# A change to a kernel

A Trainium2 kernel in raw Bass. Each change is traced through the code before it is run; then its result is given, and at the end why.

## The inputs

From the reference program:

~~~python
D_MODEL = 2048
BATCH = 1
SEQ = 256
DEPTH = 1
S5_GROUP_CH = 16
S5_STATE = 64
S5_WIDTH = D_MODEL
S5_GROUPS = S5_WIDTH // S5_GROUP_CH
DT_MIN = 1e-3
DT_MAX = 1e-1
DN_QK_HEADS = 16
DN_V_HEADS = 32
DN_HEAD_DIM = 128
DN_KEY_WIDTH = DN_QK_HEADS * DN_HEAD_DIM
DN_VALUE_WIDTH = DN_V_HEADS * DN_HEAD_DIM
DN_CONV_CH = 2 * DN_KEY_WIDTH + DN_VALUE_WIDTH
DN_CONV = 4
DN_CHUNK = 64
N_EXPERTS = 32
TOP_K = 4
D_EXPERT = 512
SWIGLU_LIMIT = 7.0
SWIGLU_ALPHA = 1.702
MOE_BLOCK = 128
DEEPNORM_ALPHA = (2 * DEPTH) ** 0.25
DEEPNORM_BETA = (8 * DEPTH) ** -0.25
LN_EPS = 1e-5
RMS_EPS = 1e-6
L2_EPS = 1e-6
S5_MAX_REAL = -1e-4
OFF_S5 = 0
OFF_QKV = OFF_S5 + S5_WIDTH
OFF_Z = OFF_QKV + DN_CONV_CH
OFF_BETA = OFF_Z + DN_VALUE_WIDTH
OFF_DECAY = OFF_BETA + DN_V_HEADS
OFF_GATE_S5 = OFF_DECAY + DN_V_HEADS
OFF_GATE_DN = OFF_GATE_S5 + D_MODEL
IN_COLS = OFF_GATE_DN + D_MODEL
kernel_name = 'hybrid_s5_gdn_moe_deepnorm'
~~~

The reference program's inputs, by name, type and shape:

~~~text
x: float32 [1, 256, 2048]
w_in: float32 [1, 2048, 18496]
dn_conv_w: float32 [1, 8192, 4]
dn_a_log: float32 [1, 32]
dn_dt_bias: float32 [1, 32]
dn_norm_w: float32 [1, 128]
w_dn_out: float32 [1, 4096, 2048]
s5_lam_re: float32 [1, 128, 64]
s5_lam_im: float32 [1, 128, 64]
s5_log_dt: float32 [1, 128]
s5_b_re: float32 [1, 128, 64, 16]
s5_b_im: float32 [1, 128, 64, 16]
s5_c_re: float32 [1, 128, 16, 64]
s5_c_im: float32 [1, 128, 16, 64]
s5_d: float32 [1, 128, 16]
w_glu_a: float32 [1, 2048, 2048]
w_glu_b: float32 [1, 2048, 2048]
w_mix_out: float32 [1, 2048, 2048]
ln1_g: float32 [1, 2048]
ln1_b: float32 [1, 2048]
w_router: float32 [1, 2048, 32]
b_router: float32 [1, 32]
w_gate: float32 [1, 32, 2048, 512]
b_gate: float32 [1, 32, 512]
w_up: float32 [1, 32, 2048, 512]
b_up: float32 [1, 32, 512]
w_down: float32 [1, 32, 512, 2048]
b_down: float32 [1, 32, 2048]
ln2_g: float32 [1, 2048]
ln2_b: float32 [1, 2048]
~~~

## The kernel

This version passes the check below. Parts that the changes do not touch are left out, as marked.

~~~python
import math
from contextlib import ExitStack
import concourse.bass as bass
from concourse import mybir
ALU = mybir.AluOpType
ACT = mybir.ActivationFunctionType
F32 = mybir.dt.float32
I32 = mybir.dt.int32
AX_X = mybir.AxisListType.X
P = 128
T = 256
MT = T // P
D = 2048
KD = D // P
SC = 256
RING = 3
H_V, H_QK = 32, 16
GROUPS = 8
GV, GQ = H_V // GROUPS, H_QK // GROUPS
LEVELS = 7
OFF_Q = 2048
OFF_K = OFF_Q + H_QK * P
OFF_V = OFF_K + H_QK * P
OFF_Z = OFF_V + H_V * P
OFF_BD = OFF_Z + H_V * P
OFF_GS5 = OFF_BD + 2 * H_V
OFF_GDN = OFF_GS5 + D
STEPS = 64
NCH = T // STEPS
NJ = 64
N_E, TOP_K, F_E = 32, 4, 512
KF = F_E // P
ALPHA = 2.0 ** 0.25
LIMIT, SW_ALPHA = 7.0, 1.702
LN_EPS, RMS_EPS, L2_EPS = 1e-5, 1e-6, 1e-6
TWO_PI = 2.0 * math.pi
TWO_PI_HI = 6.28125
TWO_PI_LO = TWO_PI - TWO_PI_HI
PI_SAFE = 3.1415925
S_GROUP = 0
S_U = S_GROUP + 6 * GROUPS
S_DN = S_U + 8
S_GLU = S_DN + 24
S_MIX = S_GLU + 24
U_USE = 2 * GROUPS
DN_USE = U_USE + 3
GLU_USE = DN_USE + 8
GS5_USE = U_USE + 2
MIX_USE = (GLU_USE + 8, GLU_USE + 8, GS5_USE + 8)
def build(nc, x, w_in, conv_w, a_log, dt_bias, norm_w, w_dn, lam_re, lam_im, log_dt, b_re, b_im, c_re, c_im,
          d_skip, w_glu_a, w_glu_b, w_mix, ln1_g, ln1_b, w_router, b_router, w_gate, b_gate, w_up, b_up,
          w_down, b_down, ln2_g, ln2_b, out):
    ds = bass.ds
    with ExitStack() as ctx:
        def sb(name, shape, dt=F32):
            return ctx.enter_context(nc.sbuf_tensor(name, shape, dt))
        def sem(name):
            return ctx.enter_context(nc.semaphore(name))
        ps = [ctx.enter_context(nc.psum_tensor(f"bank{i}", [P, 512], F32)) for i in range(8)]
        ident = sb("ident", [P, P])
        masks = sb("masks", [P, 8 * P])
        upper = masks[:, 0:P]
        ones = sb("ones", [P, P])
# ... lines 64 to 84 left out
        ARENA = 51000
        arena = sb("arena", [P, ARENA])
        def at(off, *dims):
            n = 1
            for d in dims:
                n *= d
            assert off + n <= ARENA, (off, dims)
            v = arena[:, off:off + n]
            if len(dims) == 1:
                return v
            names = "abcde"[:len(dims)]
            return v.rearrange(f"p ({' '.join(names)}) -> p {' '.join(names)}",
                               **{names[i]: dims[i] for i in range(1, len(dims))})
        ring = at(0, RING, KD, SC)
        XT = 12288
        xT = at(XT, KD, T)
        OT = 16384
        oT = at(OT, H_V, T)
        SH = 24576
# ... lines 104 to 116 left out
        R = at(SH + 7936, GV, P)
# ... lines 118 to 131 left out
        SS = at(SS0, STEPS + 1, 2, NJ)
        BT0 = SS0 + (STEPS + 1) * 2 * NJ
        BT = at(BT0, 2, KD, P)
        CT = at(BT0 + 4096, 2, KD, P)
        MG = BT0 + 8192
        mg = at(MG, KD, T)
        TM = MG + 4096
        Arr = at(TM, 2, NJ)
        Aim = at(TM + 128, 2, NJ)
        m1 = at(TM + 256, 2, NJ)
        m2 = at(TM + 384, 2, NJ)
# ... lines 143 to 154 left out
        h1 = at(SH, MT, D)
        acc = at(SH + 4096, MT, D)
        lnrow = at(XT, 2, D)
        h1T = at(XT, KD, T)
        GW = at(SH + 8192, KD, F_E)
        UW = at(SH + 16384, KD, F_E)
        DW = at(OT, KF, D)
# ... lines 162 to 166 left out
        brow = at(6144, 2, F_E)
        wr = at(7168, KD, N_E)
        ln2row = at(8192, 2, D)
        rt = at(TM, 8, MT, N_E)
        wt = rt[:, 0]
        rm = sb("rm", [P, 8, MT])
        wtT = at(TM + 512, T)[0:N_E]
        const_ready = sem("const_ready")
        load_free, scan_begun = sem("load_free"), sem("scan_begun")
        pro_loaded = sem("pro_loaded")
        slot_loaded = [sem(f"slot{i}_loaded") for i in range(RING)]
        bank_ready = [sem(f"bank{i}_ready") for i in range(3)]
        bank_taken = [sem(f"bank{i}_taken") for i in range(3)]
        xt_ready, xt_taken = sem("xt_ready"), sem("xt_taken")
        bd_ready, glog_ready, gcum_ready, prologue_done = (sem("bd_ready"), sem("glog_ready"), sem("gcum_ready"),
                                                           sem("prologue_done"))
        sp_in, sp_done, kd_in, kd_out = sem("sp_in"), sem("sp_done"), sem("kd_in"), sem("kd_out")
        s5_dve, s5_act, ln_act, rev_ready = sem("s5_dve"), sem("s5_act"), sem("ln_act"), sem("rev_ready")
# ... lines 185 to 198 left out
        s5_loaded, s5_tr, s5_trc, s5_step = sem("s5_loaded"), sem("s5_tr"), sem("s5_trc"), sem("s5_step")
        uch_ready = sem("uch_ready")
        bu_ready, bu_taken, chunk_filled, scan_done = (sem("bu_ready"), sem("bu_taken"), sem("chunk_filled"),
                                                       sem("scan_done"))
        y_ready, y_taken, gd_ready, merged_ready = sem("y_ready"), sem("y_taken"), sem("gd_ready"), sem("merged_ready")
        gelu_done = sem("gelu_done")
        glu_ready, glu_used = sem("glu_ready"), sem("glu_used")
        x_loaded, ln_loaded, ln_step = sem("x_loaded"), sem("ln_loaded"), sem("ln_step")
        h1_ready, ht_ready, ht_taken, logit_ready, wt_ready, wtt_ready, wtt_taken = (
            sem("h1_ready"), sem("ht_ready"), sem("ht_taken"), sem("logit_ready"), sem("wt_ready"),
            sem("wtt_ready"), sem("wtt_taken"))
        rt_loaded, rexp_in, rexp_out = sem("rt_loaded"), sem("rexp_in"), sem("rexp_out")
        bd2_ready, acc0_ready = sem("bd2_ready"), sem("acc0_ready")
        gw_loaded, uw_loaded, dw_loaded, brow_loaded = (sem("gw_loaded"), sem("uw_loaded"), sem("dw_loaded"),
                                                        sem("brow_loaded"))
        gate_done, gate_taken, up_done, up_taken = sem("gate_done"), sem("gate_taken"), sem("up_done"), sem("up_taken")
        sig_ready, hb_ready = sem("sig_ready"), sem("hb_ready")
        htr_ready, htr_taken = sem("htr_ready"), sem("htr_taken")
        dn_ready = [sem(f"down_bank{i}_ready") for i in range(2)]
        dn_taken = [sem(f"down_bank{i}_taken") for i in range(2)]
        ln2_loaded, out_ready, out_done = sem("ln2_loaded"), sem("out_ready"), sem("out_done")
        def in_rows(w):
            return w.rearrange("(p k) n -> p k n", k=KD)
        def tile_rows(w):
            return w.rearrange("(k p) n -> p k n", p=P)
        block = ctx.enter_context(nc.Block())
        @block.sync
        def _(sp):
# ... lines 227 to 231 left out
            sp.dma_start(normw, norm_w.rearrange("(p o) -> p o", o=1)).then_inc(pro_loaded, 16)
            def load_slot(buf, src, bank, taken):
                sp.wait_ge(bank_taken[bank], taken)
                sp.sem_inc(load_free, 1)
                sp.dma_start(ring[:, buf], src).then_inc(slot_loaded[buf], 16)
# ... lines 237 to 248 left out
            for c, cc in enumerate((c_re, c_im)):
                sp.dma_start(craw[:, c], cc.rearrange("(k a) q n -> (a q) k n", k=KD)).then_inc(s5_loaded, 16)
            sp.dma_start(dsk, d_skip.rearrange("(k a) q -> (a q) k", k=KD), allow_slow_non_contiguous=True).then_inc(s5_loaded, 16)
            with sp.Fori(0, 2) as q:
                for r in range(3):
# ... lines 254 to 266 left out
            sp.wait_ge(phase_done[2], 4)
            sp.dma_start(h1, x[0].rearrange("(m p) d -> p m d", p=P)).then_inc(x_loaded, 16)
            sp.dma_start(lnrow[:, 0], ln1_g.partition_broadcast(P)).then_inc(ln_loaded, 16)
            sp.dma_start(lnrow[:, 1], ln1_b.partition_broadcast(P)).then_inc(ln_loaded, 16)
            for r in range(1, 2):
                load_slot((S_MIX + r) % RING, tile_rows(w_mix[:, SC * r:SC * r + SC]), r, MIX_USE[r] + 1)
            with sp.Fori(0, 2) as q:
                for r in range(2, 5):
                    load_slot((S_MIX + r) % RING, tile_rows(w_mix[:, ds(768 * q + SC * r, SC)]), r % 3,
                              MIX_USE[r % 3] + r // 3 + 1 + q)
            def load_gate(e):
                sp.dma_start(GW.rearrange("p k n -> p (k n)"),
                             w_gate[ds(e, 1)].rearrange("o (p k) n -> p (o k n)", k=KD)).then_inc(gw_loaded, 16)
            def load_up(e):
                sp.dma_start(brow[:, 0], b_gate[ds(e, 1)].rearrange("o n -> (o n)").partition_broadcast(P)).then_inc(brow_loaded, 16)
                sp.dma_start(brow[:, 1], b_up[ds(e, 1)].rearrange("o n -> (o n)").partition_broadcast(P)).then_inc(brow_loaded, 16)
                sp.dma_start(UW.rearrange("p k n -> p (k n)"),
                             w_up[ds(e, 1)].rearrange("o (p k) n -> p (o k n)", k=KD)).then_inc(uw_loaded, 16)
            def load_down(e):
                sp.dma_start(DW.rearrange("p k n -> p (k n)"),
                             w_down[ds(e, 1)].rearrange("o (p k) n -> p (o k n)", k=KF)).then_inc(dw_loaded, 16)
            load_gate(0)
            sp.wait_ge(phase_done[3], 4)
            sp.dma_start(wr, w_router.rearrange("(p k) e -> p k e", k=KD)).then_inc(rt_loaded, 16)
            sp.dma_start(rt[:, 7, 0], b_router.partition_broadcast(P)).then_inc(rt_loaded, 16)
            sp.dma_start(rt[:, 7, 1], b_router.partition_broadcast(P)).then_inc(rt_loaded, 16)
            sp.dma_start(bdn[0:N_E, :], b_down).then_inc(rt_loaded, 16)
            load_up(0)
            sp.dma_start(ln2row[:, 0], ln2_g.partition_broadcast(P)).then_inc(ln2_loaded, 16)
            sp.dma_start(ln2row[:, 1], ln2_b.partition_broadcast(P)).then_inc(ln2_loaded, 16)
            with sp.Fori(0, N_E - 1) as e:
                sp.wait_ge(gate_done, e + 1)
                sp.sem_inc(load_free, 1)
                load_gate(e + 1)
                sp.wait_ge(dn_taken[1], 4 * e + 1)
                sp.sem_inc(load_free, 1)
                load_down(e)
                sp.wait_ge(up_taken, 2 * e + 2)
                sp.sem_inc(load_free, 1)
                load_up(e + 1)
            sp.wait_ge(dn_taken[1], 4 * N_E - 3)
            load_down(N_E - 1)
            for m in range(MT):
                sp.wait_ge(out_ready, m + 1)
                sp.dma_start(out[0, m * P:m * P + P, :], h1[:, m]).then_inc(out_done, 16)
            sp.wait_ge(out_done, 32)
        @block.gpsimd
        def _(pool):
# ... lines 315 to 349 left out
            pool.drain()
            g.tensor_scalar(halfmask[:, 0:1], halfmask[:, 1:2], -1.0, 1.0, ALU.mult, ALU.add).then_inc(const_ready, 1)
            with pool.Fori(0, GROUPS) as gi:
                for c in range(2):
# ... lines 354 to 374 left out
                g.tensor_tensor(qd.rearrange("p (b r) d -> p b r d", r=2),
                                qkT[:, 0, :, P:T].unsqueeze(2).to_broadcast([P, GQ, 2, P]),
                                Eg.rearrange("p (b r) d -> p b r d", r=2), ALU.mult)
                pool.drain()
                pool.sem_inc(aux_ready, 1)
            pool.sem_inc(phase_done[0], 1)
            pool.wait_ge(s5_step, 4)
            g.memset(SS[:, 0], 0.0)
            pool.drain()
            with pool.Fori(0, NCH) as ch:
                pool.wait_ge(chunk_filled, ch + 1)
                pool.sem_inc(scan_begun, 1)
                with pool.Fori(0, STEPS) as t:
                    prev = SS[:, ds(t, 1)].rearrange("p o c j -> p (o c) j")
                    cur = SS[:, ds(t + 1, 1)].rearrange("p o c j -> p (o c) j")
                    g.tensor_tensor(m1, Arr, prev, ALU.mult)
                    g.tensor_tensor(m2[:, 0], Aim[:, 0], SS[:, ds(t, 1), 1].rearrange("p o j -> p (o j)"), ALU.mult)
                    g.tensor_tensor(m2[:, 1], Aim[:, 1], SS[:, ds(t, 1), 0].rearrange("p o j -> p (o j)"), ALU.mult)
                    pool.drain()
                    g.tensor_tensor(m1, m1, m2, ALU.add)
                    pool.drain()
                    g.tensor_tensor(cur, cur, m1, ALU.add)
                    pool.drain()
                g.tensor_copy(SS[:, 0], SS[:, STEPS])
                pool.drain()
                pool.sem_inc(scan_done, 1)
            for i in (1, 2, 3):
                pool.sem_inc(phase_done[i], 1)
            pool.wait_ge(phase_done[2], 4)
            g.iota(rt[:, 4], pattern=[[0, MT], [-1, N_E]], base=N_E, channel_multiplier=0,
                   allow_small_or_imprecise_dtypes=True).then_inc(rev_ready, 1)
        @block.tensor
        def _(pe):
            mm, tr = nc.tensor.matmul, nc.tensor.transpose
            pe.wait_ge(pro_loaded, 96)
            pe.wait_ge(const_ready, 1)
            for i in range(8):
# ... lines 412 to 423 left out
            mm(ps[0][:, 0:64], upper, gl2, start=True, stop=True)
            mm(ps[0][:, 64:96], ones[:, :], glog[:, 0], start=True, stop=True).then_inc(gcum_ready, 1)
            pe.wait_ge(prologue_done, 1)
            def project(arrived, buf, bank, use, rhs):
                pe.wait_ge(slot_loaded[buf], arrived)
                pe.wait_ge(bank_taken[bank], use + 1)
                for ct in range(2):
                    for k in range(KD):
                        last = mm(ps[bank][:, ct * T:ct * T + T], ring[:, buf, k, ct * P:ct * P + P], rhs[:, k, :],
                                  start=k == 0, stop=k == KD - 1)
                last.then_inc(bank_ready[bank], 1)
            with pe.Fori(0, GROUPS) as g:
                for r in range(4):
# ... lines 437 to 452 left out
                for c in range(2):
                    pe.wait_ge(gu_ready, 2 * g + c + 1)
                    mm(ps[3 + 2 * c][:, :], ones[:, :], gU[:, c].rearrange("p a t -> p (a t)"),
                       start=True, stop=True).then_inc(gb_ready, 1)
                    for i in range(2):
                        for b in range(GQ):
# ... lines 459 to 510 left out
            def u_slot(s_div, r, use):
                project(16 * (s_div + 1), (S_U + r) % RING, r % 3, use, xT)
# ... lines 513 to 535 left out
            with pe.Fori(0, NCH) as ch:
# ... lines 537 to 547 left out
                for h in range(2):
                    project(16 * ((S_DN // RING + 1) + 2 * ch + h), S_DN % RING, 0, DN_USE + 2 * ch + h, xT)
                    pe.wait_ge(bank_taken[1], DN_USE + 2 * ch + h + 1)
                    for half in range(2):
                        buf = (S_DN + 1 + half) % RING
                        pe.wait_ge(slot_loaded[buf], 16 * ((S_DN + 1 + half) // RING + 1 + 2 * ch + h))
                        for ct in range(2):
                            for k in range(KD):
# ... lines 556 to 558 left out
                    last.then_inc(bank_ready[1], 1)
                pe.wait_ge(scan_done, ch + 1)
                pe.wait_ge(y_taken, ch + 1)
                for k in range(KD):
                    for i in range(4):
# ... lines 564 to 576 left out
            def mix_slot(s16, r, use):
                buf, bank = (S_MIX + r) % RING, 3 + r % 3
                pe.wait_ge(slot_loaded[buf], s16)
                pe.wait_ge(bank_taken[r % 3], use)
                for m in range(MT):
                    for k in range(KD):
                        last = mm(ps[bank][:, m * SC:m * SC + SC], mg[:, k, m * P:m * P + P], ring[:, buf, k, :],
                                  start=k == 0, stop=k == KD - 1)
                last.then_inc(bank_ready[r % 3], 1)
# ... lines 586 to 609 left out
            for m in range(MT):
                for n in range(4):
                    last = mm(ps[(2 + 4 * m + n) % 8][:, :], wtT[:, m * P:m * P + P], bdn[0:N_E, n * 512:n * 512 + 512],
                              start=True, stop=True)
            last.then_inc(bd2_ready, 1)
            pe.wait_ge(acc0_ready, 1)
            def gate(e):
                pe.wait_ge(gw_loaded, 16 * e + 16)
                pe.wait_ge(gate_taken, e + 1)
                for m in range(MT):
                    for k in range(KD):
                        last = mm(ps[m][:, :], h1T[:, k, m * P:m * P + P], GW[:, k, :], start=k == 0, stop=k == KD - 1)
                last.then_inc(gate_done, 1)
            def up(e):
                pe.wait_ge(uw_loaded, 16 * e + 16)
                for m in range(MT):
                    for k in range(KD):
                        last = mm(ps[2 + m][:, :], h1T[:, k, m * P:m * P + P], UW[:, k, :],
                                  start=k == 0, stop=k == KD - 1)
                last.then_inc(up_done, 1)
            def down(e):
                pe.wait_ge(hb_ready, e + 1)
                for m in range(MT):
                    for k in range(KF):
                        last = tr(ps[4 + m][:, k * P:k * P + P], hb[:, m, k::KF], ident[:, :])
                last.then_inc(htr_ready, 1)
                pe.wait_ge(htr_taken, e + 1)
                pe.wait_ge(dw_loaded, 16 * e + 16)
                for n in range(8):
                    pe.wait_ge(dn_taken[n % 2], 4 * e + n // 2 + 1)
                    for k in range(KF):
                        last = mm(ps[6 + n % 2][:, :], hT[:, k, (n // 4) * P:(n // 4) * P + P],
                                  DW[:, k, (n % 4) * 512:(n % 4) * 512 + 512], start=k == 0, stop=k == KF - 1)
                    last.then_inc(dn_ready[n % 2], 1)
            gate(0)
            up(0)
            with pe.Fori(1, N_E) as e:
                gate(e)
                down(e - 1)
                up(e)
            down(N_E - 1)
        @block.scalar
        def _(act):
            A = nc.scalar.activation
            for i in range(0, 8, 2):
                act.wait_ge(xt_ready, i + 1)
                nc.scalar.copy(xT[:, 2 * i:2 * i + 2, :], ps[i][:, :].rearrange("p (k t) -> p k t", k=2)).then_inc(xt_taken, 1)
            act.wait_ge(bd_ready, 1)
            bd = ps[0][:, 0:128].rearrange("p (m c) -> p m c", m=2)
# ... lines 659 to 671 left out
            with act.Fori(0, GROUPS) as g:
# ... lines 673 to 684 left out
                A(rn[:, 0:512], rn[:, 0:512], ACT.Exp, scale=-0.5, bias=lnq)
                A(rn[:, 512:1024], rn[:, 512:1024], ACT.Exp, scale=-0.5).then_inc(rn_ready, 1)
                act.wait_ge(tok_ready, g + 1)
                for c in range(2):
# ... lines 689 to 699 left out
                act.wait_ge(apply_pe, 6 * g + 2)
                nc.scalar.copy(Sst, ps[4][:, :].rearrange("p (a d) -> p a d", a=GV)).then_inc(apply_act, 1)
                act.wait_ge(apply_pe, 6 * g + 3)
                nc.scalar.copy(oT[:, ds(GV * g, GV), 0:P], ps[7][:, :].rearrange("p (a t) -> p a t", a=GV)).then_inc(apply_act, 1)
                act.wait_ge(apply_pe, 6 * g + 6)
                nc.scalar.copy(oT[:, ds(GV * g, GV), P:T], ps[6][:, :].rearrange("p (a t) -> p a t", a=GV)).then_inc(apply_act, 1)
                act.drain()
                A(sq.rearrange("p (a t) -> p a t", a=GV), oT[:, ds(GV * g, GV), :], ACT.Square).then_inc(osq_ready, 1)
# ... lines 708 to 710 left out
                act.drain()
                A(rn, rn, ACT.Exp, scale=-0.5).then_inc(orn_ready, 1)
            act.sem_inc(phase_done[0], 1)
            act.wait_ge(phase_done[0], 4)
            def take_u(bank, use, k):
                act.wait_ge(bank_ready[bank], use + 1)
                nc.scalar.copy(uT[:, k, :], ps[bank][:, :].rearrange("p (k t) -> p k t", k=2)).then_inc(bank_taken[bank], 1)
# ... lines 718 to 732 left out
            for n in range(0, 16):
# ... lines 734 to 736 left out
                if n >= 12:
                    A(dst, src, ACT.Copy, scale=-1.0).then_inc(s5_trc, 1)
                else:
                    nc.scalar.copy(dst, src).then_inc(s5_trc, 1)
            act.sem_inc(bu_taken, 1)
            view = SS[:, 1:STEPS + 1].rearrange("p t c (h k i) -> p h c i k t", h=2, i=4)
            with act.Fori(0, NCH) as ch:
                for c in range(2):
                    for kh in range(2):
                        act.wait_ge(bu_ready, 4 * ch + 2 * c + kh + 1)
                        for i in range(4):
                            nc.scalar.copy(view[:, kh, c, i], ps[4 + i][:, :].rearrange("p (k t) -> p k t", k=8))
# ... lines 749 to 751 left out
                for h in range(2):
                    act.wait_ge(bank_ready[0], DN_USE + 1 + 2 * ch + h)
                    act.wait_ge(merged_ready, 2 * ch + h + 1)
                    A(gdt, ps[0][:, :], ACT.Sigmoid)
                    act.drain()
                    act.sem_inc(bank_taken[0], 1)
                    act.sem_inc(gd_ready, 1)
            act.sem_inc(phase_done[1], 1)
            act.wait_ge(y_taken, NCH + 1)
            for i in range(4):
                last = A(uT[:, 4 * i:4 * i + 4], uT[:, 4 * i:4 * i + 4], ACT.Gelu_apprx_tanh)
            act.drain()
            act.sem_inc(gelu_done, 1)
            with act.Fori(0, 8) as c:
                act.wait_ge(glu_used, c + 1)
                act.wait_ge(bank_ready[1], GLU_USE + c + 1)
                A(ta, ps[1][:, :], ACT.Sigmoid).then_inc(bank_taken[1], 1)
                act.wait_ge(bank_ready[2], GS5_USE + 1 + c)
                A(tb, ps[2][:, :], ACT.Sigmoid).then_inc(bank_taken[2], 1)
                act.drain()
                act.sem_inc(glu_ready, 1)
# ... lines 773 to 782 left out
            for i in range(0, 8, 2):
                act.wait_ge(ht_ready, i + 1)
                nc.scalar.copy(h1T[:, 2 * i:2 * i + 2, :], ps[i][:, :].rearrange("p (k t) -> p k t", k=2)).then_inc(ht_taken, 1)
            for r in range(TOP_K):
                act.wait_ge(rexp_in, r + 1)
                A(rm[:, 4 + r], rm[:, 4 + r], ACT.Exp).then_inc(rexp_out, 1)
            def hidden(e):
                act.wait_ge(gate_taken, e + 2)
                A(sg, gb, ACT.Sigmoid, scale=SW_ALPHA).then_inc(sig_ready, 1)
            def turn(e):
                act.wait_ge(htr_ready, e + 1)
                for m in range(MT):
                    last = nc.scalar.copy(hT[:, :, m * P:m * P + P], ps[4 + m][:, :].rearrange("p (k t) -> p k t", k=KF))
                last.then_inc(htr_taken, 1)
            hidden(0)
            with act.Fori(1, N_E) as e:
                hidden(e)
                turn(e - 1)
            turn(N_E - 1)
            for m in range(MT):
                act.wait_ge(ln_step, MT + m + 1)
                v = stats[:, 50:51]
                A(v, v, ACT.Ln, bias=eps_ln)
                act.drain()
                A(v, v, ACT.Exp, scale=-0.5)
# ... lines 808 to 810 left out
        def _(dve):
            V = nc.vector
# ... lines 813 to 897 left out
                def by_head(v, width):
                    return v.unsqueeze(2).to_broadcast([P, GV, width])
# ... lines 900 to 993 left out
            for c in range(2):
                for g2 in range(2):
                    V.tensor_scalar(cwide[:, c, :, g2, :], craw[:, c], halfmask[:, g2:g2 + 1], None, ALU.mult)
            dve.drain()
            dve.sem_inc(s5_step, 1)
            dve.wait_ge(s5_trc, 16)
            dve.sem_inc(s5_step, 1)
            dve.sem_inc(y_taken, 1)
            dve.sem_inc(merged_ready, 1)
            with dve.Fori(0, NCH) as ch:
                V.tensor_copy(uch, uT[:, :, ds(STEPS * ch, STEPS)]).then_inc(uch_ready, 1)
                for h in range(2):
                    dve.wait_ge(bank_ready[1], DN_USE + 1 + 2 * ch + h)
                    dve.wait_ge(gd_ready, 2 * ch + h + 1)
                    V.tensor_tensor(mg[:, ds(4 * ch + 2 * h, 2), :], ps[1][:, :].rearrange("p (k t) -> p k t", k=2),
                                    gdt.rearrange("p (k t) -> p k t", k=2), ALU.mult)
                    dve.drain()
                    dve.sem_inc(bank_taken[1], 1)
                    dve.sem_inc(merged_ready, 1)
                dve.wait_ge(y_ready, ch + 1)
                for kh in range(2):
                    uv = uT[:, kh * 8:kh * 8 + 8, ds(STEPS * ch, STEPS)]
# ... lines 1016 to 1037 left out
            def take_mix(r, use, cols):
                dve.wait_ge(bank_ready[r % 3], use)
                hv = h1[:, :, cols]
                V.scalar_tensor_tensor(out=hv, in0=hv, scalar=ALPHA, in1=ps[3 + r % 3][:, :].rearrange("p (m n) -> p m n", m=2),
                                       op0=ALU.mult, op1=ALU.add)
                dve.drain()
                dve.sem_inc(bank_taken[r % 3], 1)
# ... lines 1045 to 1069 left out
                dve.wait_ge(ht_ready, i + 1)
                V.tensor_copy(h1T[:, 2 * i:2 * i + 2, :], ps[i][:, :].rearrange("p (k t) -> p k t", k=2)).then_inc(ht_taken, 1)
            lg, eq, oh, rev = rt[:, 1], rt[:, 2], rt[:, 3], rt[:, 4]
            dve.wait_ge(rt_loaded, 64)
            dve.wait_ge(logit_ready, 1)
            V.tensor_tensor(lg, ps[0][:, 0:MT * N_E].rearrange("p (m e) -> p m e", m=MT), rt[:, 7], ALU.add)
            V.memset(wt, 0.0)
            dve.wait_ge(rev_ready, 1)
            dve.drain()
            def wide(v):
                return v.unsqueeze(2).to_broadcast([P, MT, N_E])
            for r in range(TOP_K):
                V.tensor_reduce(rm[:, r], lg, AX_X, ALU.max)
                dve.drain()
# ... lines 1084 to 1088 left out
                dve.drain()
                V.tensor_reduce(rt[:, 5, :, 0:1].rearrange("p m o -> p (m o)"), eq, AX_X, ALU.max)
                dve.drain()
                V.tensor_tensor(oh, eq, rt[:, 5, :, 0:1].to_broadcast([P, MT, N_E]), ALU.is_equal)
                dve.drain()
                V.scalar_tensor_tensor(out=lg, in0=oh, scalar=-3.0e38, in1=lg, op0=ALU.mult, op1=ALU.add)
                dve.wait_ge(rexp_out, r + 1)
                V.tensor_tensor(oh, oh, wide(rm[:, 4 + r]), ALU.mult)
                dve.drain()
                V.tensor_tensor(wt, wt, oh, ALU.add)
                dve.drain()
            V.tensor_reduce(rm[:, 0], wt, AX_X, ALU.add)
            dve.drain()
            V.reciprocal(rm[:, 1], rm[:, 0])
# ... lines 1103 to 1106 left out
            dve.wait_ge(wtt_ready, 1)
            V.tensor_copy(wtT[:, :], ps[1][0:N_E, 0:T]).then_inc(wtt_taken, 1)
            dve.wait_ge(bd2_ready, 1)
            for m in range(MT):
                for n in range(4):
                    V.tensor_copy(acc[:, m, n * 512:n * 512 + 512], ps[(2 + 4 * m + n) % 8][:, :])
            dve.drain()
            dve.sem_inc(acc0_ready, 1)
            dve.sem_inc(gate_taken, 1)
            for b in range(2):
                dve.sem_inc(dn_taken[b], 1)
            def take_gate(e):
                dve.wait_ge(gate_done, e + 1)
                dve.wait_ge(brow_loaded, 32 * e + 32)
                for m in range(MT):
                    V.tensor_tensor(gb[:, m], ps[m][:, :], brow[:, 0], ALU.add)
                dve.drain()
                V.tensor_scalar(gb, gb, LIMIT, None, ALU.min)
                dve.drain()
                dve.sem_inc(gate_taken, 1)
            def take_up(e):
                dve.wait_ge(up_done, e + 1)
                for m in range(MT):
                    V.tensor_tensor(hb[:, m], ps[2 + m][:, :], brow[:, 1], ALU.add)
                dve.drain()
                dve.sem_inc(up_taken, 2)
                V.tensor_scalar(hb, hb, LIMIT, -LIMIT, ALU.min, ALU.max)
                dve.drain()
                V.scalar_tensor_tensor(out=hb, in0=hb, scalar=1.0, in1=gb, op0=ALU.add, op1=ALU.mult)
                dve.drain()
                dve.wait_ge(sig_ready, e + 1)
                for m in range(MT):
                    wcol = wt[:, m, ds(e, 1)] if not isinstance(e, int) else wt[:, m, e:e + 1]
                    V.scalar_tensor_tensor(out=hb[:, m], in0=hb[:, m], scalar=wcol, in1=sg[:, m],
                                           op0=ALU.mult, op1=ALU.mult)
                dve.drain()
                dve.sem_inc(hb_ready, 1)
            def add_down(e):
                for n in range(8):
                    av = acc[:, n // 4, (n % 4) * 512:(n % 4) * 512 + 512]
                    dve.wait_ge(dn_ready[n % 2], 4 * e + n // 2 + 1)
                    V.tensor_tensor(av, av, ps[6 + n % 2][:, :], ALU.add).then_inc(dn_taken[n % 2], 1)
            take_gate(0)
            take_up(0)
            with dve.Fori(1, N_E) as e:
                take_gate(e)
                add_down(e - 1)
                take_up(e)
            add_down(N_E - 1)
            dve.wait_ge(ln2_loaded, 32)
            dve.drain()
            for m in range(MT):
                V.scalar_tensor_tensor(out=h1[:, m], in0=h1[:, m], scalar=ALPHA, in1=acc[:, m], op0=ALU.mult, op1=ALU.add)
                dve.drain()
                norm(m, ln2row, MT + m)
                dve.sem_inc(out_ready, 1)
_INS = ['x', 'w_in', 'dn_conv_w', 'dn_a_log', 'dn_dt_bias', 'dn_norm_w', 'w_dn_out', 's5_lam_re', 's5_lam_im',
# ... lines 1164 to 1166 left out
def kernel(**inputs):
# ... lines 1168 to 1173 left out
    for name in _INS:
        a = _np.ascontiguousarray(inputs[name])
        arrays[f"in_{name}_dram"] = a
        ap = nc.dram_tensor(f"in_{name}_dram", a.shape, _mybir.dt.from_np(a.dtype), kind="ExternalInput").ap()
        args.append(ap if name == 'x' else ap[0])
    o = nc.dram_tensor("out_0_dram", (1, T, D), F32, kind="ExternalOutput").ap()
# ... lines 1180 to 1183 left out
~~~

## The check

Each version is built for the chip and then run in the instruction-level simulator with its race detector on. The run must end, and the outputs must be finite and agree with the reference within bounds. A version can fail by a data race, a semaphore race, a deadlock, NaN or inf, wrong values, a read of memory that it has not written, or a refusal by the build. The simulator fills memory that was never written with NaN and refuses most reads of bytes that still belong to an earlier tile. The race detector takes semaphore waits and drains, with what follows from them, as order. Queue order serves between TensorE's matmuls and transposes, except in the row-tile case below; on another engine it does not order a compute instruction's write after an earlier compute instruction's read, whatever the distance. It also counts as data races, when nothing orders them, two engines on one PSUM bank and 32-partition quadrant, reads included; two matmuls from different row tiles of one tiling mode into one bank and quadrant; and two Pool instructions in which different Q7 cores both read or both write the same 16 partitions, the cores being counted from each operand's start partition. A wait on an engine's compute instruction covers its earlier compute instructions. Most reads of SBUF or PSUM bytes last written under another tensor's name are refused, padding included.

## Change 1, to the kernel above

~~~diff
--- before.py
+++ after.py
@@ -31,6 +31,7 @@
 N_E, TOP_K, F_E = 32, 4, 512
 KF = F_E // P
 ALPHA = 2.0 ** 0.25
+CAP = 64
 LIMIT, SW_ALPHA = 7.0, 1.702
 LN_EPS, RMS_EPS, L2_EPS = 1e-5, 1e-6, 1e-6
 TWO_PI = 2.0 * math.pi
@@ -171,6 +172,17 @@
         wt = rt[:, 0]
         rm = sb("rm", [P, 8, MT])
         wtT = at(TM + 512, T)[0:N_E]
+        xg = at(2048, KD, CAP)
+        sgb = at(3072, F_E)
+        ssg = at(3584, F_E)
+        shb = at(4096, F_E)
+        shT = at(4608, KF, CAP)
+        pwT = at(4864, T)
+        ysb = at(0, D)
+        Psel = at(TM + 768, MT, CAP)
+        Pw = at(TM + 768 + MT * CAP, MT, CAP)
+        slots1 = at(TM + 768 + 2 * MT * CAP, CAP)
+        flag = sb("flag", [P, 1], I32)
         const_ready = sem("const_ready")
         load_free, scan_begun = sem("load_free"), sem("scan_begun")
         pro_loaded = sem("pro_loaded")
@@ -203,6 +215,11 @@
         y_ready, y_taken, gd_ready, merged_ready = sem("y_ready"), sem("y_taken"), sem("gd_ready"), sem("merged_ready")
         gelu_done = sem("gelu_done")
         glu_ready, glu_used = sem("glu_ready"), sem("glu_used")
+        sel_ready, pos_ready, flag_ready, upper_ready = (sem("sel_ready"), sem("pos_ready"), sem("flag_ready"),
+                                                         sem("upper_ready"))
+        p_built, xg_done, xg_taken, y_copied, sc_done, sc_taken, sdn_done = (
+            sem("p_built"), sem("xg_done"), sem("xg_taken"), sem("y_copied"), sem("sc_done"), sem("sc_taken"),
+            sem("sdn_done"))
         x_loaded, ln_loaded, ln_step = sem("x_loaded"), sem("ln_loaded"), sem("ln_step")
         h1_ready, ht_ready, ht_taken, logit_ready, wt_ready, wtt_ready, wtt_taken = (
             sem("h1_ready"), sem("ht_ready"), sem("ht_taken"), sem("logit_ready"), sem("wt_ready"),
@@ -294,18 +311,34 @@
             load_up(0)
             sp.dma_start(ln2row[:, 0], ln2_g.partition_broadcast(P)).then_inc(ln2_loaded, 16)
             sp.dma_start(ln2row[:, 1], ln2_b.partition_broadcast(P)).then_inc(ln2_loaded, 16)
-            with sp.Fori(0, N_E - 1) as e:
-                sp.wait_ge(gate_done, e + 1)
-                sp.sem_inc(load_free, 1)
-                load_gate(e + 1)
-                sp.wait_ge(dn_taken[1], 4 * e + 1)
-                sp.sem_inc(load_free, 1)
-                load_down(e)
-                sp.wait_ge(up_taken, 2 * e + 2)
-                sp.sem_inc(load_free, 1)
-                load_up(e + 1)
-            sp.wait_ge(dn_taken[1], 4 * N_E - 3)
-            load_down(N_E - 1)
+            sp.wait_ge(flag_ready, 1)
+            over = sp.value_load(flag[0:1, 0:1], min_val=0, max_val=1)
+            with sp.If(over < 1):
+                with sp.Fori(0, N_E - 1) as e:
+                    sp.wait_ge(gate_done, e + 1)
+                    sp.sem_inc(load_free, 1)
+                    load_gate(e + 1)
+                    sp.wait_ge(y_copied, 4 * e + 2)
+                    sp.sem_inc(load_free, 1)
+                    load_down(e)
+                    sp.wait_ge(up_taken, 2 * e + 2)
+                    sp.sem_inc(load_free, 1)
+                    load_up(e + 1)
+                sp.wait_ge(y_copied, 4 * N_E - 2)
+                load_down(N_E - 1)
+            with sp.If(over > 0):
+                with sp.Fori(0, N_E - 1) as e:
+                    sp.wait_ge(gate_done, e + 1)
+                    sp.sem_inc(load_free, 1)
+                    load_gate(e + 1)
+                    sp.wait_ge(dn_taken[1], 4 * e + 1)
+                    sp.sem_inc(load_free, 1)
+                    load_down(e)
+                    sp.wait_ge(up_taken, 2 * e + 2)
+                    sp.sem_inc(load_free, 1)
+                    load_up(e + 1)
+                sp.wait_ge(dn_taken[1], 4 * N_E - 3)
+                load_down(N_E - 1)
             for m in range(MT):
                 sp.wait_ge(out_ready, m + 1)
                 sp.dma_start(out[0, m * P:m * P + P, :], h1[:, m]).then_inc(out_done, 16)
@@ -378,31 +411,18 @@
                 pool.drain()
                 pool.sem_inc(aux_ready, 1)
             pool.sem_inc(phase_done[0], 1)
-            pool.wait_ge(s5_step, 4)
-            g.memset(SS[:, 0], 0.0)
-            pool.drain()
-            with pool.Fori(0, NCH) as ch:
-                pool.wait_ge(chunk_filled, ch + 1)
-                pool.sem_inc(scan_begun, 1)
-                with pool.Fori(0, STEPS) as t:
-                    prev = SS[:, ds(t, 1)].rearrange("p o c j -> p (o c) j")
-                    cur = SS[:, ds(t + 1, 1)].rearrange("p o c j -> p (o c) j")
-                    g.tensor_tensor(m1, Arr, prev, ALU.mult)
-                    g.tensor_tensor(m2[:, 0], Aim[:, 0], SS[:, ds(t, 1), 1].rearrange("p o j -> p (o j)"), ALU.mult)
-                    g.tensor_tensor(m2[:, 1], Aim[:, 1], SS[:, ds(t, 1), 0].rearrange("p o j -> p (o j)"), ALU.mult)
-                    pool.drain()
-                    g.tensor_tensor(m1, m1, m2, ALU.add)
-                    pool.drain()
-                    g.tensor_tensor(cur, cur, m1, ALU.add)
-                    pool.drain()
-                g.tensor_copy(SS[:, 0], SS[:, STEPS])
-                pool.drain()
-                pool.sem_inc(scan_done, 1)
             for i in (1, 2, 3):
                 pool.sem_inc(phase_done[i], 1)
             pool.wait_ge(phase_done[2], 4)
             g.iota(rt[:, 4], pattern=[[0, MT], [-1, N_E]], base=N_E, channel_multiplier=0,
-                   allow_small_or_imprecise_dtypes=True).then_inc(rev_ready, 1)
+                   allow_small_or_imprecise_dtypes=True)
+            g.iota(slots1, pattern=[[1, CAP]], base=1, channel_multiplier=0, allow_small_or_imprecise_dtypes=True)
+            g.memset(upper, 1.0)
+            pool.drain()
+            g.affine_select(out=upper, in_=upper, compare_op=ALU.is_ge, fill=0.0, base=0,
+                            pattern=[[1, P]], channel_multiplier=-1)
+            pool.drain()
+            pool.sem_inc(rev_ready, 1)
         @block.tensor
         def _(pe):
             mm, tr = nc.tensor.matmul, nc.tensor.transpose
@@ -613,6 +633,12 @@
                               start=True, stop=True)
             last.then_inc(bd2_ready, 1)
             pe.wait_ge(acc0_ready, 1)
+            sel = rt[:, 6]
+            mm(ps[2][:, 0:N_E], upper, sel[:, 0], start=True, stop=True)
+            mm(ps[2][:, N_E:2 * N_E], ones[:, :], sel[:, 0], start=True, stop=False)
+            mm(ps[2][:, N_E:2 * N_E], upper, sel[:, 1], start=False, stop=True)
+            mm(ps[2][:, 2 * N_E:3 * N_E], ones[:, :], sel[:, 0], start=True, stop=False)
+            mm(ps[2][:, 2 * N_E:3 * N_E], ones[:, :], sel[:, 1], start=False, stop=True).then_inc(pos_ready, 1)
             def gate(e):
                 pe.wait_ge(gw_loaded, 16 * e + 16)
                 pe.wait_ge(gate_taken, e + 1)
@@ -641,13 +667,75 @@
                         last = mm(ps[6 + n % 2][:, :], hT[:, k, (n // 4) * P:(n // 4) * P + P],
                                   DW[:, k, (n % 4) * 512:(n % 4) * 512 + 512], start=k == 0, stop=k == KF - 1)
                     last.then_inc(dn_ready[n % 2], 1)
-            gate(0)
-            up(0)
-            with pe.Fori(1, N_E) as e:
-                gate(e)
-                down(e - 1)
-                up(e)
-            down(N_E - 1)
+            def gather(e):
+                pe.wait_ge(p_built, e + 1)
+                if not isinstance(e, int):
+                    pe.wait_ge(sc_taken, 8 * e - 6)
+                for i in range(2):
+                    for k in range(8):
+                        for m in range(MT):
+                            last = mm(ps[i][:, k * CAP:k * CAP + CAP], h1[:, m, 8 * i + k::KD], Psel[:, m],
+                                      start=m == 0, stop=m == MT - 1)
+                    last.then_inc(xg_done, 1)
+            def expand(bank, w, loaded, e, done):
+                pe.wait_ge(loaded, 16 * e + 16)
+                for k in range(KD):
+                    last = mm(ps[bank][0:CAP, :], xg[:, k, :], w[:, k, :], start=k == 0, stop=k == KD - 1)
+                last.then_inc(done, 1)
+            def sgate(e):
+                pe.wait_ge(xg_taken, 2 * e + 2)
+                pe.wait_ge(gate_taken, e + 1)
+                expand(2, GW, gw_loaded, e, gate_done)
+            def sturn(e):
+                pe.wait_ge(hb_ready, e + 1)
+                for k in range(KF):
+                    tr(ps[4][:, k * CAP:k * CAP + CAP], shb[0:CAP, k::KF], ident[0:CAP, 0:CAP])
+                for m in range(MT):
+                    last = tr(ps[4][0:CAP, 256 + m * P:256 + m * P + P], Pw[:, m], ident[:, :])
+                last.then_inc(htr_ready, 1)
+            def sdown(e):
+                pe.wait_ge(htr_taken, e + 1)
+                pe.wait_ge(dw_loaded, 16 * e + 16)
+                pe.wait_ge(sc_taken, 8 * e + 4)
+                for n in range(4):
+                    pe.wait_ge(y_copied, 4 * e + n + 1)
+                    for k in range(KF):
+                        last = mm(ps[5 + n % 2][0:CAP, :], shT[:, k, :], DW[:, k, n * 512:n * 512 + 512],
+                                  start=k == 0, stop=k == KF - 1)
+                    last.then_inc(sdn_done, 1)
+            def scatter(e):
+                pe.wait_ge(y_copied, 4 * e + 6)
+                for n in range(8):
+                    pe.wait_ge(sc_taken, 8 * e + n + 1)
+                    last = mm(ps[(0, 1, 6, 7)[n % 4]][:, :], pwT[0:CAP, (n // 4) * P:(n // 4) * P + P],
+                              ysb[0:CAP, (n % 4) * 512:(n % 4) * 512 + 512], start=True, stop=True)
+                    last.then_inc(sc_done, 1)
+            def sparse(e):
+                gather(e)
+                sturn(e - 1)
+                sgate(e)
+                sdown(e - 1)
+                expand(3, UW, uw_loaded, e, up_done)
+                scatter(e - 1)
+            pe.wait_ge(flag_ready, 1)
+            over = pe.value_load(flag[0:1, 0:1], min_val=0, max_val=1)
+            with pe.If(over < 1):
+                gather(0)
+                sgate(0)
+                expand(3, UW, uw_loaded, 0, up_done)
+                with pe.Fori(1, N_E) as e:
+                    sparse(e)
+                sturn(N_E - 1)
+                sdown(N_E - 1)
+                scatter(N_E - 1)
+            with pe.If(over > 0):
+                gate(0)
+                up(0)
+                with pe.Fori(1, N_E) as e:
+                    gate(e)
+                    down(e - 1)
+                    up(e)
+                down(N_E - 1)
         @block.scalar
         def _(act):
             A = nc.scalar.activation
@@ -794,11 +882,40 @@
                 for m in range(MT):
                     last = nc.scalar.copy(hT[:, :, m * P:m * P + P], ps[4 + m][:, :].rearrange("p (k t) -> p k t", k=KF))
                 last.then_inc(htr_taken, 1)
-            hidden(0)
-            with act.Fori(1, N_E) as e:
-                hidden(e)
-                turn(e - 1)
-            turn(N_E - 1)
+            def sgather(e):
+                for i in range(2):
+                    act.wait_ge(xg_done, 2 * e + i + 1)
+                    nc.scalar.copy(xg[:, 8 * i:8 * i + 8, :], ps[i][:, :].rearrange("p (k t) -> p k t", k=8)).then_inc(xg_taken, 1)
+            def shidden(e):
+                act.wait_ge(gate_taken, e + 2)
+                A(ssg[0:CAP], sgb[0:CAP], ACT.Sigmoid, scale=SW_ALPHA).then_inc(sig_ready, 1)
+            def sturn(e):
+                act.wait_ge(htr_ready, e + 1)
+                nc.scalar.copy(shT, ps[4][:, 0:KF * CAP].rearrange("p (k t) -> p k t", k=KF))
+                nc.scalar.copy(pwT[0:CAP], ps[4][0:CAP, 256:512]).then_inc(htr_taken, 1)
+            def sdown(e):
+                for n in range(4):
+                    act.wait_ge(sdn_done, 4 * e + n + 1)
+                    nc.scalar.copy(ysb[0:CAP, n * 512:n * 512 + 512], ps[5 + n % 2][0:CAP, :]).then_inc(y_copied, 1)
+            act.wait_ge(flag_ready, 1)
+            over = act.value_load(flag[0:1, 0:1], min_val=0, max_val=1)
+            with act.If(over < 1):
+                act.sem_inc(y_copied, 2)
+                sgather(0)
+                shidden(0)
+                with act.Fori(1, N_E) as e:
+                    sgather(e)
+                    sturn(e - 1)
+                    shidden(e)
+                    sdown(e - 1)
+                sturn(N_E - 1)
+                sdown(N_E - 1)
+            with act.If(over > 0):
+                hidden(0)
+                with act.Fori(1, N_E) as e:
+                    hidden(e)
+                    turn(e - 1)
+                turn(N_E - 1)
             for m in range(MT):
                 act.wait_ge(ln_step, MT + m + 1)
                 v = stats[:, 50:51]
@@ -997,12 +1114,29 @@
             dve.drain()
             dve.sem_inc(s5_step, 1)
             dve.wait_ge(s5_trc, 16)
-            dve.sem_inc(s5_step, 1)
+            V.memset(SS[:, 0], 0.0)
+            dve.drain()
             dve.sem_inc(y_taken, 1)
             dve.sem_inc(merged_ready, 1)
             with dve.Fori(0, NCH) as ch:
                 V.tensor_copy(uch, uT[:, :, ds(STEPS * ch, STEPS)]).then_inc(uch_ready, 1)
+                dve.wait_ge(chunk_filled, ch + 1)
+                dve.sem_inc(scan_begun, 1)
                 for h in range(2):
+                    with dve.Fori(h * STEPS // 2, (h + 1) * STEPS // 2) as t:
+                        prev = SS[:, ds(t, 1)].rearrange("p o c j -> p (o c) j")
+                        cur = SS[:, ds(t + 1, 1)].rearrange("p o c j -> p (o c) j")
+                        V.tensor_tensor(m1, Arr, prev, ALU.mult)
+                        V.tensor_tensor(m2[:, 0], Aim[:, 0], SS[:, ds(t, 1), 1].rearrange("p o j -> p (o j)"), ALU.mult)
+                        V.tensor_tensor(m2[:, 1], Aim[:, 1], SS[:, ds(t, 1), 0].rearrange("p o j -> p (o j)"), ALU.mult)
+                        V.tensor_tensor(cur, cur, m1, ALU.add)
+                        dve.drain()
+                        V.tensor_tensor(cur, cur, m2, ALU.add)
+                        dve.drain()
+                    if h == 1:
+                        V.tensor_copy(SS[:, 0], SS[:, STEPS])
+                        dve.drain()
+                        dve.sem_inc(scan_done, 1)
                     dve.wait_ge(bank_ready[1], DN_USE + 1 + 2 * ch + h)
                     dve.wait_ge(gd_ready, 2 * ch + h + 1)
                     V.tensor_tensor(mg[:, ds(4 * ch + 2 * h, 2), :], ps[1][:, :].rearrange("p (k t) -> p k t", k=2),
@@ -1073,7 +1207,9 @@
             dve.wait_ge(rt_loaded, 64)
             dve.wait_ge(logit_ready, 1)
             V.tensor_tensor(lg, ps[0][:, 0:MT * N_E].rearrange("p (m e) -> p m e", m=MT), rt[:, 7], ALU.add)
+            sel = rt[:, 6]
             V.memset(wt, 0.0)
+            V.memset(sel, 0.0)
             dve.wait_ge(rev_ready, 1)
             dve.drain()
             def wide(v):
@@ -1092,7 +1228,9 @@
                 V.tensor_tensor(oh, eq, rt[:, 5, :, 0:1].to_broadcast([P, MT, N_E]), ALU.is_equal)
                 dve.drain()
                 V.scalar_tensor_tensor(out=lg, in0=oh, scalar=-3.0e38, in1=lg, op0=ALU.mult, op1=ALU.add)
+                V.tensor_tensor(sel, sel, oh, ALU.add)
                 dve.wait_ge(rexp_out, r + 1)
+                dve.drain()
                 V.tensor_tensor(oh, oh, wide(rm[:, 4 + r]), ALU.mult)
                 dve.drain()
                 V.tensor_tensor(wt, wt, oh, ALU.add)
@@ -1112,6 +1250,14 @@
                     V.tensor_copy(acc[:, m, n * 512:n * 512 + 512], ps[(2 + 4 * m + n) % 8][:, :])
             dve.drain()
             dve.sem_inc(acc0_ready, 1)
+            pos = rt[:, 5]
+            dve.wait_ge(pos_ready, 1)
+            V.tensor_copy(pos, ps[2][:, 0:MT * N_E].rearrange("p (m e) -> p m e", m=MT))
+            V.tensor_reduce(rm[:, 0, 0:1], ps[2][:, 2 * N_E:3 * N_E], AX_X, ALU.max)
+            dve.drain()
+            V.tensor_scalar(flag[:, :], rm[:, 0, 0:1], CAP + 0.5, None, ALU.is_gt)
+            dve.drain()
+            dve.sem_inc(flag_ready, 1)
             dve.sem_inc(gate_taken, 1)
             for b in range(2):
                 dve.sem_inc(dn_taken[b], 1)
@@ -1146,13 +1292,66 @@
                     av = acc[:, n // 4, (n % 4) * 512:(n % 4) * 512 + 512]
                     dve.wait_ge(dn_ready[n % 2], 4 * e + n // 2 + 1)
                     V.tensor_tensor(av, av, ps[6 + n % 2][:, :], ALU.add).then_inc(dn_taken[n % 2], 1)
-            take_gate(0)
-            take_up(0)
-            with dve.Fori(1, N_E) as e:
-                take_gate(e)
-                add_down(e - 1)
-                take_up(e)
-            add_down(N_E - 1)
+            def column(v, m, e):
+                return v[:, m, e:e + 1] if isinstance(e, int) else v[:, m, ds(e, 1)]
+            def select(e):
+                for m in range(MT):
+                    V.tensor_scalar(Psel[:, m], slots1, column(pos, m, e), column(sel, m, e), ALU.is_equal, ALU.mult)
+                dve.drain()
+                dve.sem_inc(p_built, 1)
+            def stake_gate(e):
+                dve.wait_ge(gate_done, e + 1)
+                dve.wait_ge(brow_loaded, 32 * e + 32)
+                V.tensor_tensor(sgb[0:CAP], ps[2][0:CAP, :], brow[0:CAP, 0], ALU.add)
+                dve.drain()
+                V.tensor_scalar(sgb[0:CAP], sgb[0:CAP], LIMIT, None, ALU.min)
+                dve.drain()
+                dve.sem_inc(gate_taken, 1)
+            def stake_up(e):
+                dve.wait_ge(up_done, e + 1)
+                V.tensor_tensor(shb[0:CAP], ps[3][0:CAP, :], brow[0:CAP, 1], ALU.add)
+                for m in range(MT):
+                    V.tensor_scalar(Pw[:, m], slots1, column(pos, m, e), column(wt, m, e), ALU.is_equal, ALU.mult)
+                dve.drain()
+                dve.sem_inc(up_taken, 2)
+                V.tensor_scalar(shb[0:CAP], shb[0:CAP], LIMIT, -LIMIT, ALU.min, ALU.max)
+                dve.drain()
+                V.scalar_tensor_tensor(out=shb[0:CAP], in0=shb[0:CAP], scalar=1.0, in1=sgb[0:CAP],
+                                       op0=ALU.add, op1=ALU.mult)
+                dve.drain()
+                dve.wait_ge(sig_ready, e + 1)
+                V.tensor_tensor(shb[0:CAP], shb[0:CAP], ssg[0:CAP], ALU.mult)
+                dve.drain()
+                dve.sem_inc(hb_ready, 1)
+            def add_scatter(e):
+                for n in range(8):
+                    av = acc[:, n // 4, (n % 4) * 512:(n % 4) * 512 + 512]
+                    dve.wait_ge(sc_done, 8 * e + n + 1)
+                    V.tensor_tensor(av, av, ps[(0, 1, 6, 7)[n % 4]][:, :], ALU.add).then_inc(sc_taken, 1)
+            over = dve.value_load(flag[0:1, 0:1], min_val=0, max_val=1)
+            with dve.If(over < 1):
+                dve.sem_inc(sc_taken, 4)
+                select(0)
+                stake_gate(0)
+                select(1)
+                stake_up(0)
+                with dve.Fori(1, N_E - 1) as e:
+                    stake_gate(e)
+                    select(e + 1)
+                    stake_up(e)
+                    add_scatter(e - 1)
+                stake_gate(N_E - 1)
+                stake_up(N_E - 1)
+                add_scatter(N_E - 2)
+                add_scatter(N_E - 1)
+            with dve.If(over > 0):
+                take_gate(0)
+                take_up(0)
+                with dve.Fori(1, N_E) as e:
+                    take_gate(e)
+                    add_down(e - 1)
+                    take_up(e)
+                add_down(N_E - 1)
             dve.wait_ge(ln2_loaded, 32)
             dve.drain()
             for m in range(MT):
~~~

### Trace

1. The diff, in its order.
 - `CAP = 64`. New arena views: `ysb` 0..2048, `xg` 2048..3072, `sgb` 3072, `ssg` 3584, `shb` 4096, `shT` 4608..4864, `pwT` 4864..5120; `Psel`, `Pw`, `slots1` at TM+768..TM+1088; `flag` int32. New semaphores.
 - SP: reads `flag`, then one of two load loops; the sparse one waits on `y_copied` for DW.
 - Pool: the scan is removed; `slots1` and `upper` are built before `rev_ready`.
 - PE: position matmuls in bank 2, then a sparse path (banks 0/1 gather, 2 gate, 3 up, 4 turn, 5/6 down, 0/1/6/7 scatter) or the dense path.
 - ACT and DVE: matching paths. DVE also takes over the scan, and builds `sel`, `pos` and `flag`.

2. Scan on DVE. SS[:,0] is memset after `s5_trc` 16, then drained. Step t=0 writes m1, m2[0], m2[1], then `cur = cur + m1`, drain, `cur = cur + m2`, drain. Does m1 need a drain before its read? It is a read after a write with two DVE instructions between. The Trainium skill says a stale same-engine read was seen between consecutive DVE ops and that one intervening DVE op removes it. The check denies queue order to a write after a read, and says nothing that plain of this direction. It stays a risk. The reverse direction is clean: m1 at t+1 is rewritten two drains after its read, and m2 one drain after its own. At t=31/32 the half boundary falls after a drain; at t=63 SS[64] is drained before it is copied to SS[0].

3. Can the scan's new place block? DVE raises `uch_ready`, then waits `chunk_filled` ch+1, which needs only PE and ACT work started by uch. PE's DN projections sit before its `scan_done` wait, and ACT's sigmoid needs `merged_ready` 2ch+h+1, whose first count is given before the loop. No cycle shows. ACT fills chunk ch+1 only after uch ch+1, after DVE has finished with SS for chunk ch. The removed Pool wait `s5_step` 4 goes with its increment; another waiter could only be in left-out lines.

4. Pool now raises phases 1 to 3 early. Waits for 4 still need the other engines, and DVE is the scanner, so phase 1 cannot end early. `upper` is rewritten after phase 2, with drains between memset, affine_select and the increment. DVE waits `rev_ready` before it raises `acc0_ready`, and PE waits that. Whether the mix phase or norm uses masks or TM+768 upward is in left-out lines.

5. Positions. The select keeps i-p >= 0, so `upper.T @ sel` is an inclusive count starting at 1, matching `slots1` 1..64. Tile 1 adds tile 0's total. Each bank-2 column group closes before another start clears bits. `sel` adds oh before oh is scaled, and a drain separates that read from the overwrite. The flag is max > 64.5, stored as integer 0 or 1, drained before `flag_ready`.

6. Gather. lhsT is `h1[:, m, 8*i+k::16]`, 128 columns; rhs is 64 wide; 8*64 = 512 fills a bank. Feature p*16+k matches GW's `(p k)` rows. Bank reuse: `sc_taken` starts at 4. At e=2 the wait is 10, six adds, so scatter(0) n=0..5 are consumed, the last bank-0/1 use being n=5. At e=31 the wait is 242, adds through index 237 = 8*29+5. Exact. ACT's reads of the previous gather are covered by `xg_taken`.

7. Could xg be overwritten under up(e-1)? `xg_done` for e follows that matmul on PE, and its wait covers earlier ones. `Psel` for e+1 is written after `gate_done` e+1, after gather(e). `p_built`: select(0), select(1), then 2..31, giving 32.

8. Gate and up. Bank 2 waits `gate_taken` e+1, first given after pos was read and drained. Bank 3 has no `up_taken` wait; is that open? `sturn(e-1)` waits `hb_ready` e first, so stake_up(e-1) has read bank 3. `Pw` and `shb` for e are written after `up_done` e+1, behind sturn(e-1). sgb is rewritten after `sig_ready` e; ssg after `gate_taken` e+2, whose DVE position is past the last use.

9. Turn and down. shb gives four [128,64] transposes in columns 0..255, and Pw gives two [64,128] in 256..511; identity sizes fit. `shT` and `pwT` are rewritten only after `htr_ready`, behind the earlier sdown and scatter. Down: `y_copied` starts at 2, and n waits 4e+n+1, so chunk n-2 is copied before its bank is reused. `sc_taken` 8e+4 means all scatter(e-1) adds are done, freeing bank 6. Scatter waits `y_copied` 4e+6, all four copies. ysb is rewritten only after a later `sdn_done`, behind the scatter.

10. Scatter waits 8e+n+1, i.e. index 8e+n-4, four banks in rotation. The tail calls `add_scatter(30)` and `add_scatter(31)` with no drain. Is acc chunk 0 ordered? `sc_done` 249 follows PE's wait `sc_taken` 249, 245 adds, which includes index 240. The semaphores carry it; likewise for each later chunk.

11. Deadlock over trips. At e=1 PE runs gather(1), sturn(0), sgate(1), sdown(0), up(1), scatter(0); ACT runs sgather(1), sturn(0), shidden(1), sdown(0); DVE runs gate 1, select 2, up 1, add 0. Each awaited item is earlier in its producer's order. At 31, DVE does stake_up(31) before add(30), and PE's sturn(31) comes after scatter(30); scatter n=4 needs add n=0, which DVE reaches. No cycle.

12. Loads. DW for e waits `y_copied` 4e+2, all of down(e-1) copied. UW and brow wait `up_taken`; GW waits `gate_done`. ACT gives the first 2 after the flag, so load_down(0) starts. Unselected slots give finite bias results weighted by zero. Partitions 64..127 of `ysb`, `shb`, `pwT` are never read. The dense branch keeps its counts.

13. Space: the new tail adds 320 words (1280 bytes) past wtT. UW ends at 24576+24576 = 49152, and SS0 is not printed, so the total cannot be formed; modest growth.

14. Forecast: no certain fault was found. The riskiest access is `cur = cur + m1` with no drain after m1's write; the two DVE instructions between them are what closes it. Next are the unprinted users of `masks` and the TM tail. A pass is likelier than a data race.

Verdict before the run: it passes the check (chance of passing: 68 in 100).

### Result

The version failed with a data race.

~~~text
RaceCondition: Single-core race (core 0)
READ(arena) without proper synchronization with prior op WRITE(arena) which is DVE instruction #860, but this READ is only synchronized with DVE instructions through #859.
Prior Instruction I-3736 : DVE TensorTensor out=[dt.float32@arena_set+49536:[[51000, 128], [1, 128]]] in=[dt.float32@arena_set+49280:[[51000, 128], [1, 128]], dt.float32@arena_set:R[DVE_tmp_3743][[51000, 128], [1, 128]]] op=AluOpType.mult 
Current Instruction I-3753 : DVE TensorTensor out=[dt.float32@arena_set:R[DVE_tmp_3762][[51000, 128], [1, 128]]] in=[dt.float32@arena_set:R[DVE_tmp_3762][[51000, 128], [1, 128]], dt.float32@arena_set+49536:[[51000, 128], [1, 128]]] op=AluOpType.add 
~~~

## Trying a fix

Both instructions in the message are DVE's. I-3736 writes 128 words at 49536 from a product with 49280; since `Arr` is at TM and `m1` at TM + 256, it is `V.tensor_tensor(m1, Arr, prev, ALU.mult)`, DVE instruction #860. I-3753 is `V.tensor_tensor(cur, cur, m1, ALU.add)`, synchronized only through #859. Between them stand the two `m2` products but no drain or wait, and queue order is not taken as order for this read. Steps 2 and 14 named the access but took the distance as enough. The removed Pool loop drained after the three products; the change set the fault off by moving the `m1` add ahead of the first drain. A repair must complete the `m1` write before that add. A drain directly before it does so for both halves; the existing drains still order `cur` and the next step. No second such read shows in the new printed DVE lines.

~~~diff
--- before.py
+++ after.py
@@ -1130,4 +1130,5 @@
                         V.tensor_tensor(m2[:, 0], Aim[:, 0], SS[:, ds(t, 1), 1].rearrange("p o j -> p (o j)"), ALU.mult)
                         V.tensor_tensor(m2[:, 1], Aim[:, 1], SS[:, ds(t, 1), 0].rearrange("p o j -> p (o j)"), ALU.mult)
+                        dve.drain()
                         V.tensor_tensor(cur, cur, m1, ALU.add)
                         dve.drain()
~~~

The new drain completes `m1` and both halves of `m2` before either add, and the two later drains keep `cur` and the rewrite of the products ordered. It changes no semaphore count, address or space total and cannot block. The stop came in the scan, so the routing, the flag branch and the sparse expert path may still hide a fault; their printed counts close when recounted. Left-out users of `masks` and the arena tail remain the main risk. Chance of passing: 79 in 100.

The patched version passed the check.

The pass confirms the missing order between the `m1` product and its add, and the patch cures it with real order. The run follows one branch of `flag`, so the other stays unproven; the patched version was not run on a chip. The section above says too much of step 2, which kept the access as a risk; only step 14 took the distance as enough. The drain could also stand right after the `m1` product, since `m2` is drained before its own read.

## Why change 1 failed

The deciding rule is the check's: semaphore waits and drains, with what follows from them, count as order, and queue order serves between TensorE's matmuls and transposes, except in the row-tile case. The message confirms for a DVE read after a write that instructions in between do not replace a drain. Before the change, `pool.drain()` after the three products protected these lines.

On a chip, harm is unlikely. The Trainium skill's VectorE page reports stale reads between consecutive DVE ops and says one intervening op removes them; here two intervene. It measured particular patterns, not this one, and says AWS's compiler treats such a dependency as needing a semaphore. Not run on a chip.

The trace in hindsight. Step 2 found the exact pair, `m1` written and then read by `cur = cur + m1` without a drain, and left it as a risk because the check "says nothing that plain of this direction". Step 14 then took "the two DVE instructions between them" as what closes it. That put a silicon measurement in place of the detector's rule. The check lists what counts as order and grants queue order to TensorE alone, so distance on the DVE queue closes nothing in either direction. The code offered a second sign: the diff shows the removed Pool loop with a drain after the three products, and the DVE loop with none there.

Step 14's "no certain fault was found" is therefore false: the pair is unordered on every trip of the scan. The recounts in steps 6, 9, 10 and 12 hold. Step 13 could not form the total; the message now puts TM at 49280, so TM + 1088 is 50368, under 51000.

To carry over. When a loop moves from one engine to another and its drains are rearranged, check every scratch buffer's write against its next read, and each read against the next write, for a drain or wait between them. On DVE, intervening instructions may suffice on silicon by the skill page's measurement, but this race detector does not count them.
